# A change to a kernel

A Trainium2 kernel in raw Bass. Each change is traced through the code before it is run; then its result is given, and at the end why.

## The inputs

From the reference program:

~~~python
D_MODEL = 1024
BATCH = 1
SEQ = 256
DEPTH = 2
GRID_W = 64
CTX_LEN = 256
HEAD_DIM = 64
A_HEADS = 8
A_KV_HEADS = 2
B_HEADS = 8
NB_KH_MAX = 8
NB_KW = 16
C_HEADS = 16
C_KV_HEADS = 2
C_WINDOW = 128
Q_BLOCK = 128
D_FF = 2816
CONV_W = 3
ROPE_THETA = 10000.0
LN_EPS = 1e-5
RMS_EPS = 1e-6
NEG = -1e30
DN_ALPHA = (2 * DEPTH) ** 0.25
DN_BETA = (8 * DEPTH) ** -0.25
N_EVEN = (DEPTH + 1) // 2
N_ODD = DEPTH // 2
A_Q = A_HEADS * HEAD_DIM
A_KV = A_KV_HEADS * HEAD_DIM
B_W = B_HEADS * HEAD_DIM
EVEN_IN = A_Q + 2 * A_KV + 3 * B_W
EVEN_MIX = A_Q + B_W
C_Q = C_HEADS * HEAD_DIM
C_KV = C_KV_HEADS * HEAD_DIM
ODD_IN = C_Q + 2 * C_KV
ODD_MIX = C_Q
EPS = 1e-6
CONV_CH = 512
CONV_WIDTH = 31
N_HEADS = 8
V_DIM = 2 * HEAD_DIM
QK_W = N_HEADS * 2 * HEAD_DIM
ATTN_W = N_HEADS * V_DIM
ROPE_BASE = 10000.0
POOL_CH = 512
POOL_WINDOWS = (2, 4, 8, 16)
POOL_GROUP = POOL_CH // len(POOL_WINDOWS)
N_BRANCH = 3
D_FF_2 = -(-(8 * D_MODEL) // (3 * 256)) * 256
N_MOD = 6
COL_A = 0
def setup_inputs(seed=0):
    out = dict(first_inputs(seed))
    for name, value in second_inputs(seed + 1).items():
        if name != "x":
            out[name + "_2"] = value
    return out
def setup_inputs(seed=0):
    import zlib
    import numpy as np
    out = dict(_drawn_inputs(seed))
    spreads = {}
    factors = {'ctx': 4.601,
     'ada_b': 5.574,
     'ev_q_gain': 8.0,
     'ev_k_gain': 8.0,
     'ev_rpb': 8.0,
     'od_sink': 8.0,
     'ffn_conv_b': 8.0,
     'g_pre_mix_2': 6.291,
     'g_post_mix_2': 6.661,
     'b_gate_2': 8.0,
     'conv_b_2': 8.0,
     'conv_ln_g_2': 8.0,
     'conv_ln_b_2': 8.0,
     'lam_q1_2': 8.0,
     'lam_k1_2': 8.0,
     'lam_q2_2': 3.695,
     'lam_k2_2': 4.314,
     'subln_g_2': 8.0,
     'g_pre_ffn_2': 5.025,
     'g_post_ffn_2': 7.005}
    for name, (base, spread) in spreads.items():
        noise = np.random.default_rng([zlib.crc32(name.encode()), seed]).standard_normal(out[name].shape)
        drawn = base * np.exp(spread * noise) if base else spread * noise
        out[name] = __import__('jax').numpy.asarray(drawn.astype(out[name].dtype))
    for name, factor in factors.items():
        out[name] = (out[name] * factor).astype(out[name].dtype)
    return out
~~~

## The kernel

This version passes the check below. Parts that the changes do not touch are left out, as marked.

~~~python
from contextlib import ExitStack
import math
import numpy as np
import concourse.bass as bass
from concourse import mybir
F32 = mybir.dt.float32
F32R = mybir.dt.float32r
ALU = mybir.AluOpType
ACT = mybir.ActivationFunctionType
AX_X = mybir.AxisListType.X
P = 128
D = 1024
KC = D // P
S = 256
TOK = 2 * S
TT = TOK // P
HD = 64
FF = 2816
FC = FF // P
# ... lines 20 to 38 left out
    at, out = 0, {}
# ... lines 40 to 49 left out
C_COS, C_SIN, C_ONE, C_ID, C_ROT, C_HEAD, C_EDGE = 0, S, 2 * S, 2 * S + P, 2 * S + 2 * P, 2 * S + 3 * P, 2 * S + 4 * P
# ... lines 51 to 54 left out
ROOTS, NORMS, X_READS = 5, 4 * KC, 4 * KC
class Linear:
    def __init__(self, name, groups, tiles, n, emptied, kind="features", halved=True, source=None, first=0, skip=0):
        self.name, self.groups, self.tiles, self.n, self.kind, self.halved = name, groups, tiles, n, kind, halved
        self.emptied = emptied if isinstance(emptied, tuple) else (emptied, emptied)
        self.per = len(tiles)
        self.source, self.first, self.skip = source or name, first, skip
        self.step = 8 if name.startswith("branch") else RING if self.per == 1 else 2
    def tiles_of(self, g, j):
        return self.tiles[j]
    def halved_at(self, g):
        return self.halved
def plan_linears():
# ... lines 68 to 71 left out
    for l in range(2):
# ... lines 73 to 82 left out
        plan.append(Linear(f"mix1_{l}", 8, [8], n, "scalar"))
        plan += [Linear(f"up1_{l}", 2 * FC, [8], n, "vector"), Linear(f"down1_{l}", 8, DOWN, n, "scalar")]
    plan += [Linear(f"{k}_0_ctx", 8, [8], S, "scalar", source=f"{k}_0", first=S) for k in ("k", "v")]
    for l in range(2):
        n = TOK if l == 0 else S
        if l == 1:
            plan += [Linear(f"{k}_1_ctx", 8, [8], S, "scalar", source=f"{k}_1", first=S) for k in ("k", "v")]
        plan += [Linear(f"glu_{l}", 8, [8], n, ("scalar", "vector")), Linear(f"p_{l}", 4, [8], n, "scalar"),
                 Linear(f"q_{l}", 8, [8], n, "scalar")]
        plan += [Linear(f"{k}_{l}", 8, [8], S, "scalar") for k in ("k", "v")]
        plan += [Linear(f"gate_{l}_{i}", 8, [8], n, "scalar") for i in range(3)]
        plan += [
# ... lines 95 to 101 stand in the diff
        if l == 0:
            modulation(2, 1, 0)
        plan += [Linear(f"up2_{l}", 2 * FC, [8], n, ("scalar", "vector"))]
        if l == 0:
            plan += [Linear("down2_0", 4, DOWN, n, "scalar")]
            plan += [Linear(f"down2_0_{k}", 4, DOWN, S, "scalar", source="down2_0", first=first, skip=4)
                     for k, first in (("ctx", S), ("lat", 0))]
        else:
            plan += [Linear("down2_1", 8, DOWN, n, "scalar")]
    slab, emptied, last, half = 0, {"scalar": 0, "vector": 0}, {0: None, 1: None}, 0
# ... lines 112 to 114 left out
        L.empty0 = dict(emptied)
        L.before = dict(last)
# ... lines 117 to 124 left out
def build(nc, T):
    LIN, ORDER = plan_linears()
    ctx = ExitStack()
    with ctx:
        def sem(name):
            return ctx.enter_context(nc.semaphore(name))
        bank = [ctx.enter_context(nc.psum_tensor(f"bank{i}", [P, 512], F32)) for i in range(8)]
# ... lines 132 to 136 left out
        def view(name, at, words, dt=F32):
            return nc.alloc_sbuf_tensor_at(name, [P, words], dt, offset=at)
        def sb(name, words):
            return view(name, region(words), words)
        R_H, R_L = region(KC * TOK), region(KC * TOK)
        R_1, R_2, R_C = region(24 * TOK), region(24 * TOK), region(8 * TOK)
# ... lines 143 to 147 left out
        HF = view("h_space", R_H, KC * TOK)
        LF = view("l_space", R_L, KC * TOK)
        SC_ = view("conv_space", R_C, 8 * TOK)
        TMP_ = sb("tmp", 2 * TOK)
        RS_ = sb("rstd", TOK)
# ... lines 153 to 160 left out
        small = sb("small", 16)
        nsink = sb("minus_sink", 16)
        NS = 32
        smax = sb("smax", NS)
        ssum = sb("ssum", NS)
        srec = sb("srec", NS)
        ssink = sb("ssink", NS)
        assert where[0] <= nc.sbuf_usable_end
# ... lines 169 to 180 stand in the diff
        ROOT = [RS_[:, :], TMP_[:, 0:TOK]]
        VT = VT_[:, :].rearrange("p (t d) -> p t d", t=TT)
        MOD = mod[:, :].rearrange("p (k j s) -> p k j s", k=4, s=2)
        MDS = mods[:, :].rearrange("p (l k c s) -> p l k c s", l=2, k=4, s=2)
        UW = S + 2 * CONV_PAD
        U_ = BIG[:, 16 * TOK:16 * TOK + 4 * 2 * UW]
        U = U_.rearrange("p (c s n) -> p c s n", c=4, s=2)
        PW = S + 2 * POOL_PAD
        PADS = BIG[:, 0:12 * PW]
        PP = PADS[:, 0:8 * PW].rearrange("p (c s n) -> p c s n", c=4, s=2)
# ... lines 191 to 197 left out
        ONES, IDENT = con[:, C_ONE:C_ONE + P], con[:, C_ID:C_ID + P]
        ROT, HEADS = con[:, C_ROT:C_ROT + P], con[:, C_HEAD:C_HEAD + P]
        PROB = [HS[:, i, :] for i in range(6)]
        PROBT = [HS[:, 6 + i, :] for i in range(2)]
        PAIR_PROBT = PROBT + [SC[:, 2 + i, :] for i in range(2)]
        PAIR_SCORES = [bank[i] for i in (2, 3, 4, 1)]
        DIFF_SCORES = [bank[i] for i in (2, 3, 4, 0)]
        OUTB = bank[7]
        def vcol(layer, at, n=1):
# ... lines 207 to 209 left out
        emptied = {"scalar": sem("banks_emptied_by_scalar"), "vector": sem("banks_emptied_by_vector")}
# ... lines 211 to 213 left out
        silu_c, padded_clear, rows_clear, pick_ready = sem("silu_c_ready"), sem("padded_clear"), sem("mod_rows_clear"), sem("pick_ready")
        high_ready, low_ready = sem("weights_high_ready"), sem("weights_low_ready")
        t_ready, hh_ready = sem("values_to_halve"), sem("high_half_ready")
        half_ready = sem("scalar_streams_ready")
        h_ready = sem("both_halves_ready")
# ... lines 219 to 223 left out
        stat_done = sem("stat_done")
        root_ready = sem("root_ready")
        norm_ready = sem("normed_chunk_ready")
# ... lines 227 to 230 left out
        hsq_ready, hsum_done, hroot_ready, hnorm_done = sem("head_square"), sem("head_sum"), sem("head_root"), sem("head_norm")
        sc_done, nm_ready, ex_ready, pr_ready = sem("scores_done"), sem("max_ready"), sem("exp_ready"), sem("probs_ready")
        tr_done, pt_ready, pv_done, o_ready = sem("probs_turned"), sem("turned_copied"), sem("pv_done"), sem("o_ready")
        sig_ready, tap_ready = sem("sigmoid_ready"), sem("conv_centre_ready")
        hid_ready = sem("hidden_ready")
        conv_ready = sem("conv_ready")
# ... lines 237 to 243 stand in the diff
        tap_done = sem("filter_tap_done")
        value_turned, value_copied = sem("values_turned"), sem("values_copied")
        merge_step = sem("merge_sum_done")
        small_ready = sem("small_ready")
        class Own:
            def __init__(self, eng, s):
# ... lines 250 to 261 left out
        class At:
# ... lines 263 to 283 left out
            def halved(self, j):
# ... lines 285 to 300 left out
        def turns(eng, L, body, ahead=None, between=None):
            def group(at):
                if ahead is not None:
                    for j in range(L.per):
                        ahead(at.later(j + AHEAD_SLABS))
                        if between is not None:
                            between(at.g * L.per + j)
                if body is not None:
                    body(at)
            whole = L.groups // L.step
            whole = whole if whole > 3 else 0
            for g in range(L.step if whole else L.groups):
                group(At(L, g, g % L.step, None))
            if whole:
                with eng.Fori(1, whole - 1) as turn:
                    for u in range(L.step):
                        group(At(L, turn * L.step + u, u, turn))
                for g in range((whole - 1) * L.step, L.groups):
                    group(At(L, g, g % L.step, None))
        def begin(L, ahead):
            for k in range(AHEAD_SLABS):
                ahead((At(L, k // L.per, k // L.per, None), k % L.per))
        def streams(ap, ns):
            return ap.rearrange("p (s n) -> p s n", s=ns)
        def units_pair(qchunk, kchunk, chunk0, vcols, tiles, mask, sink, shared):
            out = []
            for c in range(8 if sink else 4):
                for qt in tiles:
# ... lines 329 to 331 left out
                    halves = [slice(HD * i, HD * i + HD) for i in range(2)]
                    out.append(dict(
# ... lines 334 to 339 left out
                        rows=halves, out=O[:, chunk0 + c, qt * P:(qt + 1) * P]))
            return out
        def units_diff(tiles):
            out = []
            for h in range(8):
                for qt in tiles:
# ... lines 346 to 349 left out
                    out.append(dict(subs=subs, T=keys.stop - keys.start, masks=None, diff=True, sink=None,
                                    v=[[VT[:, k0 + t, h * P:(h + 1) * P] for t in range((keys.stop - keys.start) // P)]],
                                    rows=[slice(0, P)], out=O[:, h, qt * P:(qt + 1) * P]))
# ... lines 353 to 379 left out
        for share, last in zip(TAP_SHARE, CONV_DONE):
# ... lines 381 to 383 left out
        def _(sp):
# ... lines 385 to 407 left out
        def _(pe):
            n = Tally()
            def linear(name, rhs, waits=(), extra=None, arriving=None, between=None):
# ... lines 411 to 425 left out
                def tile(at, j, i, kc):
# ... lines 427 to 429 left out
                    first, last = kc == 0, j == L.per - 1 and i == tiles - 1
                    if L.halved_at(at.u):
                        high, low = rhs(kc, at)
# ... lines 433 to 439 left out
                def arrived(kc):
                    pe.wait_ge(arriving[0], arriving[1] + kc + 1)
                def group(at):
# ... lines 443 to 458 left out
                    kc = 0
# ... lines 460 to 485 left out
            def mod_turn(name):
                space = MODS[name][1]
                n["rows"] += 1
                pe.wait_ge(rows_copied, n["rows"])
# ... lines 490 to 493 left out
            def stat(src, chunks, width, ready, b):
# ... lines 495 to 498 left out
                ins.then_inc(stat_done, 1)
            def rope(chunk, after):
# ... lines 501 to 504 left out
                pe.matmul(bank[2 + n["rope"] % 2][:, 0:S], ROT, chunk, start=True, stop=True).then_inc(rope_mm, 1)
            def value_turn(src, last, tiles):
                n["value"] += 1
                j = n["value"]
                pe.wait_ge(emptied["scalar"], last)
# ... lines 510 to 514 left out
            def values_by_token(name, spaces, beside=None):
                L = LIN[name]
                at, tiles = L.empty0["scalar"], L.n // P
                def extra(g):
# ... lines 519 to 524 left out
            def attend(name):
                units, beside = ATT[name], BESIDE[name]
                diff = units[0]["diff"]
                sets = 1 if diff else 2
                banks, probt = (DIFF_SCORES, PROBT) if diff else (PAIR_SCORES, PAIR_PROBT)
# ... lines 530 to 536 left out
                def turn(u):
                    for i in range(sets):
                        k = sets * u + i
# ... lines 540 to 542 left out
                        src = PROB[(2 * u + 2 - sets + i) % 6]
                        for t in range(units[u]["T"] // P):
                            ins = pe.transpose(bank[5 + k % 2][:, t * P:(t + 1) * P], src[:, t * P:(t + 1) * P], IDENT)
                        ins.then_inc(tr_done, 1)
                def values(u):
                    pe.wait_ge(pt_ready, t0 + sets * (u + 1))
                    if u0 + u:
                        pe.wait_ge(o_ready, u0 + u)
                    unit = units[u]
# ... lines 552 to 560 stand in the diff
                for u in range(len(units)):
                    if u + AHEAD < len(units):
                        scores(u + AHEAD)
                    for k in range(u * slabs // len(units), (u + 1) * slabs // len(units)):
                        if k == 16:
                            pe.wait_ge(rows_copied, n["rows"] + 1)
                        mod_slab(beside[k // 16], k % 16)
# ... lines 568 to 571 left out
                if not diff:
                    pe.wait_ge(rows_copied, n["rows"] + 2)
# ... lines 574 to 579 left out
            def chunk_ready(count=KC):
                n["h"] += count
                return [(h_ready, n["h"])]
# ... lines 583 to 601 left out
            pe.wait_ge(silu_c, 1)
# ... lines 603 to 607 left out
            for l in range(2):
                w = TOK if l == 0 else S
                if l == 0:
                    linear("ev_qk", of_h(TOK), arriving=coming())
                    def head_norm(g):
# ... lines 613 to 615 left out
                        pe.matmul(bank[6 + g % 2][:, :], HEADS, QK[:, 8 + g, :], start=True, stop=True).then_inc(hsum_done, 1)
# ... lines 617 to 626 left out
                else:
# ... lines 628 to 634 left out
                    pe.wait_ge(emptied["scalar"], LIN["od_q"].empty0["scalar"] + 8)
# ... lines 636 to 667 left out
            for l in range(2):
                w = TOK if l == 0 else S
                linear(f"glu_{l}", of_h(w), arriving=coming())
                linear(f"p_{l}", of_h(w))
                linear(f"q_{l}", of_h(w))
                eq, ek = (LIN[f"{k}_{l}"].empty0["scalar"] for k in ("q", "k"))
                linear(f"k_{l}", of_h(LIN[f"k_{l}"].n), extra=lambda g: rope(QK[:, g, 0:S], (emptied["scalar"], eq + g + 1)))
                values_by_token(f"v_{l}", VALUES2,
                                lambda g: rope(QK[:, 8 + g, 0:S], (emptied["scalar"], ek + g + 1)))
                for i in range(3):
                    linear(f"gate_{l}_{i}", of_h(w), extra=lambda g: conv_norm(8 * i + g, l, w))
# ... lines 679 to 699 stand in the diff
                for part in beside:
                    stored()
                linear(f"out_{l}", of_h(w), arriving=coming())
                if l == 0:
                    mod_rows("2_1_0", range(3))
                else:
                    mod_rows("2_1_2", range(3))
                stat(lambda c: QK[:, 8, 0:w], 1, w, presum, 3)
# ... lines 708 to 711 left out
                stat(lambda c: QK[:, 8 + c, 0:w], KC, w, sq_ready, 3)
# ... lines 713 to 732 left out
        def _(act):
            n = Tally()
            def ahead(what):
# ... lines 736 to 740 left out
                nc.scalar.copy(wh[:, cols], raw[:, cols]).then_inc(high_ready, 1)
            def products(name, body, between=None):
                turns(act, LIN[name], body, ahead, between)
# ... lines 744 to 758 left out
            def values_by_token(name, spaces, beside=None, between=None):
                L = LIN[name]
                tiles, first = L.n // P, L.first // P
                def turned(c):
# ... lines 763 to 765 left out
                    nc.scalar.copy(VT[:, first:first + tiles, c * P:(c + 1) * P], src).then_inc(value_copied, 1)
                def one(at):
                    act.wait_ge(slab_done, at.full())
                    nc.scalar.copy(spaces[at.g % 2][:, 0:L.n], bank[at.u % 2][:, 0:L.n]).then_inc(emptied["scalar"], 1)
# ... lines 770 to 775 left out
            def mod_copy(name):
                L, (b, space, _) = LIN["mod" + name], MODS[name]
                act.wait_ge(slab_done, At(L, 3, 1, None).full())
                nc.scalar.copy(space[:, 0:256], bank[b][:, 0:256]).then_inc(rows_copied, 1)
            def gated(name, k, gate, ns, beside=None):
                def one(at):
# ... lines 782 to 784 left out
                    for s in range(ns):
                        cols = slice(s * S, s * S + S)
                        ins = nc.scalar.activation(TMP[:, at.u % 2, cols], bank[at.u % 2][:, cols], ACT.Copy,
                                                   scale=MOD[:, k, bass.ds(at.g + gate, 1), s])
# ... lines 789 to 793 left out
            def squares(src, dst, count, ready, done=sq_ready):
                for c in range(count):
                    n[ready] += 1
                    act.wait_ge(ready, n[ready])
                    nc.scalar.activation(dst(c), src(c), ACT.Square).then_inc(done, 1)
            def root(b, w, scale, eps, first=0):
                n["stat"] += 1
                act.wait_ge(stat_done, n["stat"])
                nc.scalar.activation(RS_[:, first:first + w], bank[b][:, 0:w], ACT.Sqrt, scale=scale,
                                     bias=small[:, eps:eps + 1]).then_inc(root_ready, 1)
            def high(dst, src, count, w, ready=None):
                for c in range(count):
# ... lines 806 to 808 left out
                    nc.scalar.copy(dst(c)[:, 0:w], src(c)[:, 0:w]).then_inc(hh_ready, 1)
# ... lines 810 to 812 left out
            def modulate(l, k, kind, shift, ns, rooted, L=None, before=None):
                mine = range(ns) if rooted else range(ns - 1)
                for step in range(KC + 2):
# ... lines 816 to 818 left out
                    if 0 <= c < KC and len(mine):
# ... lines 820 to 826 left out
                        for s in mine:
                            cols = slice(s * S, s * S + S)
                            src = O[:, c, cols] if rooted else X[:, c, cols]
                            ins = nc.scalar.activation(O[:, c, cols], src, ACT.Identity, scale=MDS[:, l, kind, c, s:s + 1],
                                                       bias=MOD[:, k, shift + c, s:s + 1])
# ... lines 832 to 843 left out
            def gain(ln, vl, c, w):
                n["norm"] += 1
                act.wait_ge(norm_ready, n["norm"])
                nc.scalar.activation(X[:, c, 0:w], X[:, c, 0:w], ACT.Identity, scale=vcol(vl, V1["ln_g"] + 8 * ln + c),
                                     bias=vcol(vl, V1["ln_b"] + 8 * ln + c)).then_inc(x_ready, 1)
# ... lines 849 to 857 left out
            def modulated(l, k, c, s):
# ... lines 859 to 861 left out
                nc.scalar.activation(O[:, c, cols], O[:, c, cols], ACT.Identity, scale=MDS[:, l, 0, c, s:s + 1],
                                     bias=MOD[:, k, c, s:s + 1]).then_inc(half_ready, 1)
# ... lines 864 to 874 left out
            def attend(name, finish, vl=0):
                units, beside = ATT[name], BESIDE[name]
                diff = units[0]["diff"]
                sets = 1 if diff else 2
                banks, probt = (DIFF_SCORES, PROBT) if diff else (PAIR_SCORES, PAIR_PROBT)
                half = len(units) // len(beside)
                j0, u0, t0 = n["sub"], n["unit"], n["turned"]
                def exps(u):
                    unit = units[u]
                    for i in range(2):
# ... lines 885 to 892 left out
                        nc.scalar.activation(PROB[j % 6][:, 0:unit["T"]], banks[j % 4][:, 0:unit["T"]], ACT.Exp,
                                             bias=m,
                                             accum_out=ssum[:, j % NS:j % NS + 1]).then_inc(ex_ready, 1)
                def copy(u):
                    w = units[u]["T"]
                    for i in range(sets):
                        k = sets * u + i
                        act.wait_ge(tr_done, t0 + k + 1)
                        if u >= 2:
                            act.wait_ge(pv_done, u0 + u - 1)
                        nc.scalar.copy(probt[k % len(probt)][:, 0:w], bank[5 + k % 2][:, 0:w]).then_inc(pt_ready, 1)
# ... lines 904 to 929 left out
            for l in range(2):
                w, ns = (TOK, 2) if l == 0 else (S, 1)
                n["layer"] = l
                if l == 0:
# ... lines 934 to 938 left out
                    def head_root(g):
# ... lines 940 to 942 left out
                        nc.scalar.activation(RS_[:, :], bank[6 + g % 2][:, :], ACT.Sqrt, scale=1.0 / HD,
                                             bias=small[:, 1:2]).then_inc(hroot_ready, 1)
# ... lines 945 to 971 left out
                def silu_last(u, count):
                    act.wait_ge(emptied["vector"], count)
                    nc.scalar.activation(SC[:, u, 0:w], SC[:, u, 0:w], ACT.Silu).then_inc(sig_ready, 1)
                def high_last(f, u, count):
                    act.wait_ge(prod_ready, count)
                    nc.scalar.copy(FH[:, bass.ds(f - 1, 1), 0:w], SC[:, u:u + 1, 0:w]).then_inc(fh_ready, 1)
                def conv3(at):
# ... lines 979 to 982 left out
                    nc.scalar.activation(SC[:, at.u, 0:w], bank[at.u % 2][:, 0:w], ACT.Identity,
                                         scale=vcol(l, at.g + (V1["conv_w"] + 2 * FC)),
                                         bias=vcol(l, at.g + V1["conv_b"])).then_inc(tap_ready, 1)
# ... lines 986 to 998 left out
            def squares_centred(first):
                for c in range(first, first + 4):
                    n[cent_ready] += 1
                    act.wait_ge(cent_ready, n[cent_ready])
                    nc.scalar.activation(O[:, c, 0:S], X[:, c, 0:S], ACT.Square).then_inc(pool_sq, 1)
# ... lines 1004 to 1035 left out
            def conv_norm(g, l, w):
# ... lines 1037 to 1043 left out
                elif step == 6:
                    for c in range(4):
                        n["norm"] += 1
                        act.wait_ge(norm_ready, n["norm"])
                        nc.scalar.activation(CV[:, c, 0:w], CV[:, c, 0:w], ACT.Silu, scale=vcol(l, V2["conv_ln_g"] + c),
                                             bias=vcol(l, V2["conv_ln_b"] + c)).then_inc(silu_c, 1)
            for l in range(2):
# ... lines 1051 to 1064 left out
                def gate(first, i):
                    def one(at):
                        act.wait_ge(slab_done, at.full())
                        nc.scalar.activation(G[:, at.g + first, 0:w], bank[at.u % 2][:, 0:w], ACT.Sigmoid,
                                             bias=vcol(l, at.g + (V2["b_gate"] + first))).then_inc(emptied["scalar"], 1)
                        conv_norm(8 * i + at.g, l, w)
                    return one
                for i in range(3):
                    if i == 1:
                        act.wait_ge(pool_ready, 4 * (l + 1))
                    elif i == 2:
                        act.wait_ge(conv_ready, 4 * (l + 1))
                    products(f"gate_{l}_{i}", gate(GATES[i], i))
                def scaled(at):
                    act.wait_ge(slab_done, at.full())
                    nc.scalar.activation(PM[:, at.g, 0:w], bank[at.u % 2][:, 0:w], ACT.Copy,
# ... lines 1081 to 1097 stand in the diff
                products(f"merge_{l}", merged)
                n["merge"] += 16
                plain(f"out_{l}", QK[:, 0:8, :], QK[:, 8:16, :])
                root(3, w, 1.0 / D, 1)
                for c in range(KC):
                    act.wait_ge(x_ready, X_READS + 24 * l + c + 1)
                    nc.scalar.activation(QK[:, 8 + c, 0:w], X[:, c, 0:w], ACT.Square).then_inc(sq_ready, 1)
                L = LIN[f"up2_{l}"]
                root(3, w, 1.0 / D, 1)
# ... lines 1107 to 1111 left out
                def high_hidden(f, u, count):
                    act.wait_ge(emptied["vector"], count)
                    nc.scalar.copy(FH[:, bass.ds(f - 1, 1), 0:w], SC[:, u:u + 1, 0:w]).then_inc(fh_ready, 1)
                def silu_half(at):
                    f = at.over(2)
                    if at.u % 2 == 0:
# ... lines 1118 to 1120 left out
                        nc.scalar.activation(SC[:, at.u, 0:w], bank[0][:, 0:w], ACT.Silu).then_inc(emptied["scalar"], 1)
# ... lines 1122 to 1138 left out
        def _(dve):
# ... lines 1140 to 1142 left out
            def ahead(what):
# ... lines 1144 to 1146 left out
                dve.wait_ge(high_ready, at.halved(j))
                cols = slice(at.slot(j), at.slot(j) + at.L.tiles_of(at.u, j) * P)
                v.tensor_tensor(wl[:, cols], raw[:, cols], wh[:, cols].bitcast(F32), ALU.subtract).then_inc(low_ready, 1)
            def products(name, body=None, between=None):
                turns(dve, LIN[name], body, ahead, between)
            def mod_store(name):
# ... lines 1153 to 1159 left out
                rows = slice(16 * i, 16 * i + 16)
# ... lines 1161 to 1179 left out
            def low(dst, src, highs, count, w):
                for c in range(count):
                    n["hh"] += 1
                    dve.wait_ge(hh_ready, n["hh"])
                    v.tensor_tensor(dst(c)[:, 0:w], src(c)[:, 0:w], highs(c)[:, 0:w].bitcast(F32),
                                    ALU.subtract).then_inc(h_ready, 1)
            def modulate(l, k, kind, shift, ns, rooted, L=None, before=None):
                lag = 2 if before is not None else 0
                w = ns * S
                for step in range(KC + lag + 2):
# ... lines 1190 to 1205 left out
                    if c >= 0:
                        n["hh"] += 1
                        dve.wait_ge(hh_ready, n["hh"])
# ... lines 1209 to 1228 left out
            def inverse(w, first=0):
                n["root"] += 1
                n["stat"] += 1
                dve.wait_ge(root_ready, n["root"])
                own.link(v.reciprocal(RS_[:, first:first + w], RS_[:, first:first + w]))
# ... lines 1234 to 1272 left out
            def attend(name, lam=None, finish=None, opens=None):
# ... lines 1274 to 1276 left out
                def maxima(u):
                    unit = units[u]
# ... lines 1279 to 1292 left out
                def normalise(u):
                    unit = units[u]
# ... lines 1295 to 1356 left out
            for l in range(2):
# ... lines 1358 to 1407 left out
                def low_last(f, u, count):
                    dve.wait_ge(fh_ready, count)
                    v.tensor_tensor(FL[:, bass.ds(f - 1, 1), 0:w], SC[:, u:u + 1, 0:w],
                                    FH[:, bass.ds(f - 1, 1), 0:w].bitcast(F32), ALU.subtract).then_inc(hid_ready, 1)
                def conv3(at):
# ... lines 1413 to 1415 left out
                    v.scalar_tensor_tensor(y[:, :, 1:S], u[:, :, 0:S - 1], vcol(l, at.g + V1["conv_w"]),
                                           y[:, :, 1:S], ALU.mult, ALU.add).then_inc(tap_left, 1)
                    dve.wait_ge(tap_left, at.g + (n["tap"] + 1))
                    v.scalar_tensor_tensor(y[:, :, 0:S - 1], u[:, :, 1:S], vcol(l, at.g + (V1["conv_w"] + 4 * FC)),
                                           y[:, :, 0:S - 1], ALU.mult, ALU.add).then_inc(emptied["vector"], 1)
# ... lines 1421 to 1476 left out
            for l in range(2):
                w, ns = (TOK, 2) if l == 0 else (S, 1)
                minus_lam = small[:, 10 + l:11 + l]
                def unit(at):
                    if at.u % 2:
# ... lines 1482 to 1484 left out
                        v.tensor_tensor(U[:, i, 0:ns, CONV_PAD:CONV_PAD + S], streams(bank[1][:, 0:w], ns),
                                        streams(TMP[:, i % 2, 0:w], ns), ALU.mult).then_inc(emptied["vector"], 1)
                products(f"glu_{l}", unit)
                dve.wait_ge(emptied["vector"], LIN[f"glu_{l}"].empty0["vector"] + 4)
                def cvs(c):
                    return streams(CV[:, c, 0:w], ns)
                for c in range(4):
                    v.tensor_scalar(cvs(c), U[:, c, 0:ns, 0:S], vcol(l, V2["conv_w"] + c * CONV_TAPS),
                                    vcol(l, V2["conv_b"] + c), ALU.mult, ALU.add).then_inc(tap_done, 1)
# ... lines 1494 to 1508 left out
                def conv_norm(g):
# ... lines 1510 to 1514 left out
                    elif step == 2:
                        dve.wait_ge(conv_ready, 4 * (l + 1))
                        centre(CV, 4, w, 1.0 / 512)
                    elif step == 5:
                        inverse(w)
                    elif step == 6:
                        normed(CV, 4, w)
# ... lines 1522 to 1527 stand in the diff
                    dve.wait_ge(slab_done, at.full())
                    t = G[:, space, 0:w]
                    v.tensor_tensor(t, bank[at.u % 2][:, 0:w], t, ALU.mult).then_inc(emptied["vector"], 1)
                    if space == c:
                        return
# ... lines 1533 to 1550 stand in the diff
                def merge(at):
                    gate_product(at, at.g, at.g + 8)
                    if at.g:
                        low_merged(at.g - 1)
                products(f"merge_{l}", merge)
                low_merged(7)
                n["merge"] += 16
                products(f"out_{l}")
                inverse(w)
                for c in range(KC + 1):
                    if c < KC:
                        own.inc(v.tensor_tensor(QK[:, c, 0:w], QK[:, c, 0:w], RS_[:, 0:w], ALU.mult))
# ... lines 1563 to 1576 left out
                def low_last(f, u, count):
                    dve.wait_ge(fh_ready, count)
                    v.tensor_tensor(FL[:, bass.ds(f - 1, 1), 0:w], SC[:, u:u + 1, 0:w],
                                    FH[:, bass.ds(f - 1, 1), 0:w].bitcast(F32), ALU.subtract).then_inc(hid_ready, 1)
                def hidden(at):
                    f = at.over(2)
                    if at.u % 2:
# ... lines 1584 to 1586 left out
                        dve.wait_ge(emptied["scalar"], f + (at.L.empty0["scalar"] + 1))
                        v.tensor_tensor(SC[:, at.u - 1, 0:w], bank[1][:, 0:w], SC[:, at.u - 1, 0:w],
                                        ALU.mult).then_inc(emptied["vector"], 1)
# ... lines 1590 to 1608 left out
        def _(pool):
# ... lines 1610 to 1617 left out
            pool.wait_ge(h_ready, 1)
# ... lines 1619 to 1641 left out
            def sum_squares(name, sq):
                L = LIN[name]
                acc = sq[:, 0, 0:L.n]
                for c in range(1, KC):
                    pool.wait_ge(emptied["scalar"], L.empty0["scalar"] + c + 1)
# ... lines 1647 to 1679 left out
            for l in range(2):
                if l == 1:
                    pool.wait_ge(h_ready, 4 * KC)
                    pool.dma_start(X[:, :, S:TOK], T["ctx2"]).then_inc(ctx_in, 16)
                    two_sums(HS, slice(S, TOK), pool_sq, lambda c: c + 1)
                sum_rows(l, 16 * l)
                sum_rows(l, 16 * l + 8)
                if l == 1:
                    two_sums(O, slice(0, S), pool_sq, lambda c: KC + c + 1)
                    square_rows(slice(0, S), X_READS - KC)
                pool.wait_ge(x_ready, 16 * (l + 1))
# ... lines 1691 to 1697 stand in the diff
                    pool.wait_ge(emptied["scalar"], L.empty0["scalar"] + i + 1)
                    src, width, last = PP[:, i, 0:ns, :], PW, 1
                    for d in range(i + 1):
                        dst = (PT0, PT1)[d % 2][:, 0:ns, :]
                        width -= last
                        own.link(g.tensor_tensor(dst[:, :, 0:width], src[:, :, 0:width], src[:, :, last:last + width], ALU.add))
                        src, last = dst, 2 * last
                    half = POOL_WINDOWS[i] // 2
                    win = src[:, :, POOL_PAD - half:POOL_PAD - half + S]
                    out = streams(PM[:, i, 0:ns * S], ns)
                    own.link(g.tensor_scalar(out, win, 1.0 / POOL_WINDOWS[i], None, ALU.mult))
                    for e in range(2):
                        cols = slice(0, POOL_PAD) if e == 0 else slice(S - POOL_PAD, S)
# ... lines 1711 to 1714 left out
                    g.tensor_tensor(out, out, PP[:, i, 0:ns, POOL_PAD:POOL_PAD + S], ALU.subtract).then_inc(pool_ready, 1)
# ... lines 1716 to 1734 left out
def kernel(**inputs):
# ... lines 1736 to 1792 left out
        for i, first in enumerate(GATES):
# ... lines 1794 to 1817 left out
    for i in range(P):
        low = i % half < half // 2
        rot[i + half // 2 if low else i - half // 2, i] = -1.0 if low else 1.0
    head = np.kron(np.eye(2), np.ones((HD, HD)))
# ... lines 1822 to 1829 left out
    first = np.clip(col - 8, 0, GRID_W - 16)
# ... lines 1831 to 1845 left out
~~~

## The check

Each version is built for the chip and then run in the instruction-level simulator with its race detector on. The run must end, and the outputs must be finite and agree with the reference within bounds. A version can fail by a data race, a semaphore race, a deadlock, NaN or inf, wrong values, a read of memory that it has not written, or a refusal by the build. The simulator fills memory that was never written with NaN and refuses most reads of bytes that still belong to an earlier tile.

## Change 1, to the kernel above

~~~diff
--- before.py
+++ after.py
@@ -95,7 +95,7 @@
                  Linear(f"group_{l}", 4, [1], n, "scalar", halved=False)]
         modulation(2, l, *((1, 2) if l == 0 else (1,)))
         plan += [
-                 Linear(f"branch_{l}", 16, [4], n, "vector", halved=False),
+                 Linear(f"branch_{l}", 16, [4], n, "vector"),
                  Linear(f"merge_{l}", 8, [8], n, "vector"), Linear(f"out_{l}", 8, [8], n, "scalar")]
         if l == 1:
             modulation(2, 1, 2)
@@ -169,12 +169,13 @@
         HH_, HL_ = view("h_high", R_H, KC * TOK, F32R), view("h_low", R_L, KC * TOK, F32R)
         FH_, FL_ = view("f_high", R_1, FC * TOK, F32R), view("f_low", R_2, FC * TOK, F32R)
         OHL = view("o_halves", R_2, 16 * TOK, F32R)
+        CL_ = view("conv_low", R_C, 8 * TOK, F32R)
         wh, wl = view("w_high", R_WH, RING * SLAB * P, F32R), view("w_low", R_W, RING * SLAB * P, F32R)
         def chunks(t, c):
             return t[:, :].rearrange("p (c n) -> p c n", c=c)
         X, QK, G, SC = chunks(X_, KC), chunks(QK_, 16), chunks(BIG, 24), chunks(SC_, 8)
         HH, HL, FH, FL, OH = chunks(HH_, KC), chunks(HL_, KC), chunks(FH_, FC), chunks(FL_, FC), chunks(OHL, 16)
-        HS, O = chunks(HF, KC), chunks(LF, KC)
+        HS, O, CL = chunks(HF, KC), chunks(LF, KC), chunks(CL_, 8)
         CV, PM = SC[:, 0:4, :], SC[:, 4:8, :]
         TMP = chunks(TMP_, 2)
         VALUES1, VALUES2 = [SC[:, i, :] for i in range(2)], [G[:, 22 + i, :] for i in range(2)]
@@ -237,7 +238,8 @@
         pad_ready, pool_ready = sem("pads_ready"), sem("pooled_ready")
         bias_ready = sem("bias_ready")
         lam_ready, lam_exp = sem("lam_ready"), sem("lam_exp")
-        sub_sq = sem("subln_square")
+        sub_sq, sub_root, sub_inverse = sem("subln_square"), sem("subln_root"), sem("subln_inverse")
+        diagonal_ready, head_turned = sem("head_diagonal_ready"), sem("head_turned_and_scaled")
         out_sem = sem("out_stored")
         act_own, dve_own = sem("act_own"), sem("dve_own")
         tap_left = sem("conv_left_tap_done")
@@ -552,9 +554,11 @@
                     last = unit["T"] // P - 1
                     for t in range(last + 1):
                         for i, rows in enumerate(unit["rows"]):
-                            ins = pe.matmul(OUTB[rows, 0:P], unit["v"][i][t],
-                                            probt[(sets * u + i) % len(probt)][:, t * P:(t + 1) * P],
-                                            start=(t == 0), stop=(t == last))
+                            p = probt[(sets * u + i) % len(probt)][:, t * P:(t + 1) * P]
+                            if diff:
+                                ins = pe.matmul(OUTB[:, 0:P], p, unit["v"][i][t], start=(t == 0), stop=(t == last))
+                            else:
+                                ins = pe.matmul(OUTB[rows, 0:P], unit["v"][i][t], p, start=(t == 0), stop=(t == last))
                     ins.then_inc(pv_done, 1)
                 for u in range(AHEAD):
                     scores(u)
@@ -679,21 +683,30 @@
                 n["pool"] += 4
                 linear(f"group_{l}", lambda kc, at: PM[:, at.g, 0:w], [(pool_ready, n["pool"])])
                 g4 = LIN[f"group_{l}"]
-                pe.wait_ge(root_ready, ROOTS + 15 * l + 2)
+                pe.wait_ge(root_ready, ROOTS + 8 * l + 2)
                 pe.wait_ge(emptied["scalar"], g4.empty0["scalar"] + 4)
                 attend(f"diff_{l}")
-                def head_sum(h):
-                    pe.wait_ge(sub_sq, 8 * l + h + 1)
-                    if h >= 2:
-                        pe.wait_ge(root_ready, ROOTS + 15 * l + 2 + h - 1)
-                    pe.matmul(bank[2 + h % 2][:, 0:w], ONES, QK[:, h, 0:w], start=True, stop=True).then_inc(stat_done, 1)
-                head_sum(0)
                 pe.wait_ge(o_ready, n["unit"])
                 beside = BESIDE[f"diff_{l}"]
                 pe.wait_ge(rows_copied, n["rows"] + len(beside))
-                linear(f"branch_{l}", lambda kc, at: (CV, PM)[at.g % 2][:, kc, 0:w],
-                       [(silu_c, 1 + 4 * (l + 1)), (emptied["scalar"], g4.empty0["scalar"] + 4)],
-                       extra=lambda g: head_sum((g + 1) // 2) if g % 2 and g < 15 else None)
+                halves = chunk_ready()[0][1]
+                def head(g):
+                    if g == 0:
+                        pe.wait_ge(h_ready, halves)
+                    if g % 2 == 0:
+                        return
+                    h = g // 2
+                    pe.wait_ge(diagonal_ready, 8 * l + h + 1)
+                    if h > 1:
+                        pe.wait_ge(h_ready, halves + h - 1)
+                    for t in range(w // P):
+                        cols = slice(t * P, t * P + P)
+                        ins = pe.matmul(bank[2 + h % 2][:, cols], O[:, h, cols], QK[:, 8 + h, cols], start=True, stop=True)
+                    ins.then_inc(head_turned, 1)
+                def branch_halves(kc, at):
+                    c = 4 * (at.g % 2) + kc
+                    return HH[:, c, 0:w], CL[:, c, 0:w]
+                linear(f"branch_{l}", branch_halves, [(h_ready, halves - 4)], extra=head)
                 for part in beside:
                     mod_turn(part)
                 linear(f"merge_{l}", lambda kc, at: (OH[:, kc, 0:w], OH[:, 8 + kc, 0:w]), arriving=coming())
@@ -1081,17 +1094,42 @@
                                          scale=vcol(l, at.g + V2["pool_scale"])).then_inc(emptied["scalar"], 1)
                 products(f"group_{l}", scaled)
                 def square_out(h):
-                    nc.scalar.activation(QK[:, h, 0:w], O[:, h, 0:w], ACT.Square).then_inc(sub_sq, 1)
+                    for t in range(w // P):
+                        cols = slice(t * P, t * P + P)
+                        nc.scalar.activation(QK[:, h, cols], O[:, h, cols], ACT.Square,
+                                             accum_out=ssink[:, 4 * h + t:4 * h + t + 1]).then_inc(sub_sq, 1)
+                def diagonal(h):
+                    for t in range(w // P):
+                        cols, r = slice(t * P, t * P + P), srec[:, 4 * h + t:4 * h + t + 1]
+                        ins = nc.scalar.activation(QK[:, 8 + h, cols], IDENT, ACT.Copy, scale=r)
+                    ins.then_inc(diagonal_ready, 1)
+                def high_branch(first):
+                    for c in range(first, first + 4):
+                        nc.scalar.copy(HH[:, c, 0:w], SC[:, c, 0:w]).then_inc(hh_ready, 1)
                 attend(f"diff_{l}", square_out)
+                act.wait_ge(silu_c, 1 + 4 * (l + 1))
+                high_branch(0)
+                begin(LIN[f"branch_{l}"], ahead)
+                act.wait_ge(emptied["scalar"], LIN[f"group_{l}"].empty0["scalar"] + 4)
+                act.wait_ge(pv_done, n["unit"])
+                high_branch(4)
                 act.wait_ge(o_ready, n["unit"])
                 for h in range(7 - l, 8):
                     square_out(h)
-                for h in range(8):
-                    root(2 + h % 2, w, 1.0 / P, 1)
-                    n["norm"] += 1
-                    act.wait_ge(norm_ready, n["norm"])
-                    nc.scalar.copy(OH[:, h, 0:w], O[:, h, 0:w]).then_inc(hh_ready, 1)
-                begin(LIN[f"merge_{l}"], ahead)
+                act.wait_ge(sub_sq, (32, 48)[l])
+                nc.scalar.activation(smax[:, :], ssink[:, :], ACT.Sqrt, scale=1.0 / P, bias=small[:, 1:2]).then_inc(sub_root, 1)
+                act.wait_ge(sub_inverse, l + 1)
+                diagonal(0)
+                def scaled_head(at):
+                    h = at.g // 2
+                    if at.g % 2 == 0:
+                        return
+                    act.wait_ge(head_turned, 8 * l + h + 1)
+                    nc.scalar.activation(OH[:, h, 0:w], bank[2 + h % 2][:, 0:w], ACT.Copy,
+                                         scale=small[:, 12:13]).then_inc(hh_ready, 1)
+                    if h < 7:
+                        diagonal(h + 1)
+                products(f"branch_{l}", scaled_head)
                 def merged(at):
                     act.wait_ge(merge_step, n["merge"] + 8 + at.g + 1)
                     nc.scalar.copy(HH[:, at.g, 0:w], G[:, at.g, 0:w]).then_inc(hh_ready, 1)
@@ -1522,6 +1560,11 @@
                 for i in range(3):
                     products(f"gate_{l}_{i}", lambda at: conv_norm(8 * i + at.g))
                 attend(f"diff_{l}", minus_lam)
+                low(lambda c: CL[:, c, :], lambda c: SC[:, c, :], lambda c: HH[:, c, :], 4, w)
+                begin(LIN[f"branch_{l}"], ahead)
+                low(lambda c: CL[:, 4 + c, :], lambda c: SC[:, 4 + c, :], lambda c: HH[:, 4 + c, :], 4, w)
+                dve.wait_ge(sub_root, l + 1)
+                v.reciprocal(srec[:, :], smax[:, :]).then_inc(sub_inverse, 1)
                 def low_merged(c):
                     low(lambda _: HL[:, c, :], lambda _: G[:, c, :], lambda _: HH[:, c, :], 1, w)
                 def gate_product(at, c, space):
@@ -1533,18 +1576,18 @@
                     dve.wait_ge(*at.emptied())
                     m = G[:, c, 0:w]
                     v.tensor_tensor(m, m, t, ALU.add).then_inc(merge_step, 1)
+                def low_head(h):
+                    n["hh"] += 1
+                    dve.wait_ge(hh_ready, n["hh"])
+                    v.scalar_tensor_tensor(OH[:, 8 + h, 0:w], bank[2 + h % 2][:, 0:w], small[:, 12:13],
+                                           OH[:, h, 0:w].bitcast(F32), ALU.mult, ALU.subtract).then_inc(h_ready, 1)
                 def branch(at):
                     h = at.g // 2
                     gate_product(at, h, h + 16 * (at.g % 2))
-                    if at.g % 2 == 0:
-                        inverse(w)
-                        v.scalar_tensor_tensor(O[:, h, 0:w], O[:, h, 0:w], small[:, 12:13], RS_[:, 0:w],
-                                               ALU.mult, ALU.mult).then_inc(norm_ready, 1)
-                    else:
-                        low(lambda _: OH[:, 8 + h, :], lambda _: O[:, h, :], lambda _: OH[:, h, :], 1, w)
-                turns(dve, LIN[f"branch_{l}"], branch)
-                n["norm"] += 8
-                begin(LIN[f"merge_{l}"], ahead)
+                    if at.g % 2 == 0 and h:
+                        low_head(h - 1)
+                products(f"branch_{l}", branch)
+                low_head(7)
                 for part in BESIDE[f"diff_{l}"]:
                     mod_store(part)
                 dve.wait_ge(merge_step, n["merge"] + 8)
@@ -1691,7 +1734,7 @@
                 pool.dma_start(vec[:, l * NV:l * NV + NV2], T["vecs2"][l]).then_inc(vec_in, 16)
             for l in range(2):
                 ns = 2 - l
-                pool.wait_ge(h_ready, 8 * KC + 5 * KC * l)
+                pool.wait_ge(h_ready, 8 * KC + 6 * KC * l)
                 g.memset(PADS, 0.0).then_inc(pad_ready, 1)
                 L = LIN[f"p_{l}"]
                 for i in range(4):
~~~

### Trace

1. Hunks in order.
- Plan: `branch_{l}` becomes halved (high and low weights in `wh`, `wl`).
- Views: new F32R view `CL_` over `R_C`, the bytes of `SC`.
- Semaphores: `sub_root`, `sub_inverse`, `diagonal_ready`, `head_turned`.
- PE `values`: the diff case swaps operands into `OUTB[:, 0:P]`.
- PE second loop: the root wait changes from `ROOTS + 15 * l + 2` to `ROOTS + 8 * l + 2`; `head_sum` goes; `head` turns O through banks 2 and 3; the branch reads HH and CL.
- Act: squares accumulate into `ssink`; diagonals go to `QK[8+h]`; eight `root` calls go; `smax` takes the square root; OH is scaled from PSUM.
- DVE: makes the CL lows, takes a reciprocal into `srec`, and runs `low_head`.
- Pool: the h wait goes from `5*KC*l` to `6*KC*l`.

2. Swapped matmul. `p` is [key, query] and is now stationary; `v` is [key, dim]. The result is [query, dim], so `O[:, h, qt*P:(qt+1)*P]` holds tokens on partitions. Each product is 128 columns, inside one bank, accumulated from `start=(t == 0)`. It is legal, and diff has a single entry in `rows`. Closed.

3. Sum of squares. `ssink[:, 4*h+t]` runs from 0 to 31 at l=0 and fits NS = 32. Square with `accum_out` sums over dim for each token, which is now the right axis. At l=1 only t = 0, 1 are written; columns 4h+2 and 4h+3 keep finite layer 0 values and nobody uses their reciprocals. `sub_sq` gets 8*4 = 32, then 8*2 = 16 more, matching `(32, 48)[l]`. The bias `small[:, 1:2]` is the column that `root(..., 1)` used. Closed.

4. Turn and scale. `diagonal(h)` makes IDENT scaled per partition by 1/rms, so `O.T @ diag` is [dim, token], scaled per token. `small[:, 12:13]` then scales per dim, as the old product did. The writer of that column is left out; act reads it behind `sub_inverse`, which DVE raises much later than setup. No fault is printed there.

5. Could banks 2 and 3 be overwritten early? `halves` is n["h"] after CL's eight. `low_head(k)` brings h_ready to halves+k+1. `head(h)` for h>1 waits for halves+h-1, which is `low_head(h-2)`. At h=2: halves+1, head 0 done. At h=7: halves+6, head 5 done. Act reads the bank first, and DVE waits for `hh_ready` before reading it, so no two engines meet in a bank; the Trainium skill's PSUM page makes even two simultaneous reads an error. Closed.

6. Could the loop lock between act, PE and DVE? At g=1 PE waits for diagonal 0, issued before the loop. Act's `scaled_head` at g=1 waits for `head_turned` 1, then makes diagonal 1 for PE's g=3. DVE at g=2 does `low_head(0)` after hh of head 0. A middle trip, g=9 (h=4), needs `low_head(2)`, done by DVE at g=6. At g=15, diagonal 7 was made after act's g=13. The last low is `low_head(7)` after the loop. No cycle.

7. HH over HS. `high_branch(0)` writes PROB 0..3 after act's last `copy`, which waited for the last `tr_done`, so the transposes are finished. `high_branch(4)` covers PROB 4, 5 and both PROBT, and waits for `pv_done` at n["unit"]. CL is written in place over SC after HH is made. PE waits for `halves - 4` for chunks 0..3, and `extra` at g=0 waits for `halves` before the odd groups read 4..7. The exact place of `extra` inside `group` is left out.

8. OH in `R_2`. The place of `QK_` is left out, but if it shares R_2 from its start, OH[h] falls on the dead square dump QK[h], and OH[8+h] on diagonal QK[8+h], read before `head_turned`. Nothing printed breaks.

9. Weight prefetch. The ORDER has branch directly before merge, so `products(f"branch_{l}", ...)` with `ahead` reaches merge's slabs, replacing `begin(merge)`. `begin(branch)` is added on both act and DVE. Act's copy goes first and DVE's subtraction waits for it. Closed.

10. h_ready totals. Each second layer gains eight CL increments. The pool constant goes from 5*KC to 6*KC per layer, which is +8. The merge's `coming()` follows `chunk_ready`, so its base moves too. Agrees.

11. Root counting: does `8 * l` match the roots left? The removed act loop called `root(2 + h % 2, w, 1.0 / P, 1)` for h = 0..7, eight `root_ready` increments per layer; the new `Sqrt` raises `sub_root` instead. The passing constant was 15 per layer, and 15 - 8 = 7.

12. Is 15 exact, or too small but harmless? Count from the diff point of l=0 to that of l=1 without heads. Printed: `root(3, ...)` after `out`, and `root(3, ...)` before the up2 products: two. Layer 0's down2 is split into `ctx` and `lat` parts, and `X_READS + 24 * l` confirms three sets of eight residual updates, so post-FFN norms come in two. The next pre-mix norm, ctx and latents, gives two (`root` has a `first` argument for the ctx columns). `conv_norm` gives one. Total 2+2+2+1 = 7, so 15 = 7+8. `ROOTS = 5` and `+ 2` fit likewise: four layer norms and ctx, then latents and conv. Some of these calls are in left-out lines, so the count is inferred, but both routes give 7.

13. Effect at l=0: the wait is 5+2 = 7, unchanged. At l=1 it is 5+8+2 = 15, while act has issued 5+7+2 = 14 by then. PE stops before `attend("diff_1")`. Act's next root follows `plain("out_1")`, which needs PE's products; act itself stops in the attention waiting for scores. Nobody can supply the fifteenth increment.

14. Weighing. The data path, banks and new semaphores close. The root wait is one too high by the count above, and would stop PE on every schedule at the second layer. The remaining doubt is whether an eighth root sits in left-out lines, the old 15 being a lower bound that other waits made harmless. The forecast is a deadlock.

Verdict before the run: it deadlocks (chance of passing: 35 in 100).

### Result

The version deadlocked.

~~~text
DeadlockException: Deadlock detected!
simulate(): machine quiescent with 30 timeline(s) still parked — deadlock:
  core 0 I-13281: parked on SemWait { wait: SyncWait { sync_type: semaphore, id: 137, ant_name: Some("root_ready"), wait_mode: sem_ge_imm, wait_value: Some(15), wait_reg: None }, receive_overhead_ns: 12 }
  core 0 I-1388: parked on SemWait { wait: SyncWait { sync_type: semaphore, id: 104, ant_name: Some("slab_done"), wait_mode: sem_ge_imm, wait_value: Some(641), wait_reg: None }, receive_overhead_ns: 0 }
  core 0 I-18603: parked on SemWait { wait: SyncWait { sync_type: semaphore, id: 149, ant_name: Some("max_ready"), wait_mode: sem_ge_imm, wait_value: Some(161), wait_reg: None }, receive_overhead_ns: 8 }
  core 0 I-23133: parked on SemWait { wait: SyncWait { sync_type: semaphore, id: 148, ant_name: Some("scores_done"), wait_mode: sem_ge_imm, wait_value: Some(161), wait_reg: None }, receive_overhead_ns: 7 }
[cut]
~~~

## Trying a fix

Steps 11 to 13 found it. I-13281 is parked on `root_ready` for 15, the `ROOTS + 8 * l + 2` of layer 1; the count there is likely 14. I-18603 and I-23133 wait on `max_ready` and `scores_done` for 161. The old 15 less eight removed roots leaves 7.

~~~diff
--- before.py
+++ after.py
@@ -684,5 +684,5 @@
                 linear(f"group_{l}", lambda kc, at: PM[:, at.g, 0:w], [(pool_ready, n["pool"])])
                 g4 = LIN[f"group_{l}"]
-                pe.wait_ge(root_ready, ROOTS + 8 * l + 2)
+                pe.wait_ge(root_ready, ROOTS + 7 * l + 2)
                 pe.wait_ge(emptied["scalar"], g4.empty0["scalar"] + 4)
                 attend(f"diff_{l}")
~~~

With 7 per layer the wait is 7 at layer 0, as before, and 14 at layer 1, the same root that the old wait of 22 named before eight head roots went. PE can then issue the scores for which the other engines are parked. Layer 0 has already run through the new head path. The remaining risk is a second fault in layer 1, or a left-out wait with a stale count, and values that no run has yet compared. Chance of passing: 80 in 100.

The patched version passed the check.

The run confirms that a wait for 14 is met at layer 1 and that the values then agree; the patched version was not run on a chip. It is a cure that adds no order and gives up no part of the change. The forecast's "the scores for which the other engines are parked" is too wide: `scores_done` is for scores and `max_ready` is for the maxima taken from them, but `slab_done` is for the products of a weight slab. "Likely 14" rested on left-out `root` calls. No second place shows the slip.

## Why change 1 failed

The rule is arithmetic of the code: a cumulative wait must not grow per layer by more than the increments that remain, and it must grow by exactly those to name the same increment as before. Before the change the factor 15 counted the eight head roots too. The new `Sqrt` raises `sub_root`, so it adds nothing to `root_ready`. The Trainium skill's page on debugging hangs lists unsatisfiable semaphore waits as a cause, so a chip would hang too (not run).

The trace in hindsight. The forecast was right, and steps 11 to 13 decided it. Step 12 rested on left-out lines: it guessed how the seven roots divide and why `ROOTS` is 5. The runs settle the total, since a wait for 14 is met and a wait for 15 parks, but not that division. Step 8 assumed where `QK_` lies, step 4 left the writer of `small[:, 12:13]` open, and step 7 left the place of `extra` inside `group` open; the patched version keeps all three places, and the check accepted them. Step 13's act, stopped in the attention, agrees with the parked waits there.

To carry over. When a change removes a loop of semaphore increments, subtract its exact count from every cumulative per-layer constant that counted those increments in a wait on that semaphore, and compute the wait for the second layer, since at l = 0 a wrong factor of `l` vanishes.
